# A change to a kernel

A Trainium2 kernel in raw Bass. Each change is traced through the code before it is run; then its result is given, and at the end why.

## The inputs

From the reference program:

~~~python
D_MODEL = 1024
BATCH = 1
SEQ = 256
DEPTH = 1
HEAD_DIM = 64
N_Q_HEADS = D_MODEL // HEAD_DIM
N_KV_HEADS = N_Q_HEADS // 4
Q_PER_KV = N_Q_HEADS // N_KV_HEADS
ATTN_WIDTH = N_Q_HEADS * HEAD_DIM
KV_WIDTH = N_KV_HEADS * HEAD_DIM
WINDOW = 128
ATTN_BLOCK = 128
ROPE_THETA = 10000.0
CONV_WIDTH = D_MODEL
CONV_KERNEL = 3
N_BRANCH = 2
IN_WIDTH = ATTN_WIDTH + 2 * KV_WIDTH + 3 * CONV_WIDTH + N_BRANCH * D_MODEL
N_EXPERTS = 32
TOP_K = 4
D_FF = D_MODEL
SWIGLU_LIMIT = 7.0
SWIGLU_ALPHA = 1.702
MOE_BLOCK = 128
RMS_EPS = 1e-5
kernel_name = "hybrid_swa_shortconv_moe_block"
_drawn_inputs = setup_inputs
def setup_inputs(seed: int = 0) -> dict:
    key = jax.random.key(seed)
    ks = jax.random.split(key, 20)
    f32 = jnp.float32
    nrm = lambda k, shape, s: jax.random.normal(k, shape, f32) * s
    L = DEPTH
    return {
        "x": nrm(ks[0], (BATCH, SEQ, D_MODEL), 1.0),
        "g_mix": 1.0 + nrm(ks[1], (L, D_MODEL), 0.02),
        "w_in": nrm(ks[2], (L, D_MODEL, IN_WIDTH), D_MODEL ** -0.5),
        "b_in": nrm(ks[3], (L, IN_WIDTH), 0.02),
        "sinks": nrm(ks[4], (L, N_Q_HEADS), 0.5),
        "w_conv": nrm(ks[5], (L, CONV_KERNEL, CONV_WIDTH), CONV_KERNEL ** -0.5),
        "w_attn_o": nrm(ks[6], (L, ATTN_WIDTH, D_MODEL), ATTN_WIDTH ** -0.5),
        "w_conv_o": nrm(ks[7], (L, CONV_WIDTH, D_MODEL), CONV_WIDTH ** -0.5),
        "w_out": nrm(ks[8], (L, D_MODEL, D_MODEL), D_MODEL ** -0.5),
        "g_ffn": 1.0 + nrm(ks[9], (L, D_MODEL), 0.02),
        "w_router": nrm(ks[10], (L, D_MODEL, N_EXPERTS), D_MODEL ** -0.5),
        "b_router": nrm(ks[11], (L, N_EXPERTS), 0.01),
        "w_gate": nrm(ks[12], (L, N_EXPERTS, D_MODEL, D_FF), D_MODEL ** -0.5),
        "b_gate": nrm(ks[13], (L, N_EXPERTS, D_FF), 0.02),
        "w_up": nrm(ks[14], (L, N_EXPERTS, D_MODEL, D_FF), D_MODEL ** -0.5),
        "b_up": nrm(ks[15], (L, N_EXPERTS, D_FF), 0.02),
        "w_down": nrm(ks[16], (L, N_EXPERTS, D_FF, D_MODEL), D_FF ** -0.5),
        "b_down": nrm(ks[17], (L, N_EXPERTS, D_MODEL), 0.02),
        "g_final": 1.0 + nrm(ks[18], (D_MODEL,), 0.02),
    }
def setup_inputs(seed=0):
    import zlib
    import numpy as np
    out = dict(_drawn_inputs(seed))
    spreads = {}
    factors = {'sinks': 4.911, 'b_gate': 6.776, 'b_up': 8.0, 'b_down': 6.53, 'g_final': 2.902}
    for name, (base, spread) in spreads.items():
        noise = np.random.default_rng([zlib.crc32(name.encode()), seed]).standard_normal(out[name].shape)
        drawn = base * np.exp(spread * noise) if base else spread * noise
        out[name] = __import__('jax').numpy.asarray(drawn.astype(out[name].dtype))
    for name, factor in factors.items():
        out[name] = (out[name] * factor).astype(out[name].dtype)
    return out
~~~

## The kernel

This version passes the check below. Parts that the changes do not touch are left out, as marked.

~~~python
from contextlib import ExitStack
import concourse.bass as bass
import numpy as np
from concourse import mybir
F32 = mybir.dt.float32
F32R = mybir.dt.float32r
BF16 = mybir.dt.bfloat16
I32 = mybir.dt.int32
U32 = mybir.dt.uint32
ALU = mybir.AluOpType
ACT = mybir.ActivationFunctionType
AX = mybir.AxisListType
P = 128
D = 1024
KB = D // P
T = 256
TT = T // P
HD = 64
NQ = D // HD
NKV = NQ // 4
NE = 32
TOPK = 4
EPS = 1e-5
LIMIT, ALPHA = 7.0, 1.702
CW = 64
CAP = 64
NJ = T * TOPK // CAP - 1
NK = T // CAP - 1
NEVER = 999.0
MASKED = -3.0e38
PW = 256
NIN = 6 * NKV + 2
NP1 = NIN + 12
RING1 = 3
RUN = 4
RUNS = KB // RUN
RING = 32 // RUN
AREAS = RUN // 2
PHYS = [2, 3, 4, 5, 1, 0, 6, 7]
EP = 3 * RUNS
UNROLL = 4
assert EP * UNROLL % RING == 0 and NE % UNROLL == 0
C_ID, C_TRI, C_ONE, C_M0, C_M1 = 0, 128, 256, 384, 512
C_IOTA = 768
C_COS, C_SIN = 832, 1088
C_COL = 1344
C_UP = 1346
C_W = 1410
def shape_constants():
    c = np.zeros((P, C_W), np.float32)
    p = np.arange(P)
    c[:, C_ID:C_ID + P] = np.eye(P)
    c[:, C_TRI:C_TRI + P] = p[:, None] < p[None, :]
    c[:, C_ONE:C_ONE + P] = 1.0
    c[:, C_M0:C_M0 + P] = np.where(p[None, :] <= p[:, None], 0.0, MASKED)
    dist = p[:, None] + P - np.arange(2 * P)[None, :]
    c[:, C_M1:C_M1 + 2 * P] = np.where((dist >= 0) & (dist < P), 0.0, MASKED)
    c[:, C_IOTA:C_IOTA + CW] = np.where(np.arange(CW) < CAP, np.arange(CW), -5 * T)
    half = HD // 2
    inv = np.float32(10000.0) ** (-np.arange(half, dtype=np.float32) / np.float32(half))
    ang = np.arange(T, dtype=np.float32)[None, :] * inv[p % half][:, None]
    c[:, C_COS:C_COS + T] = np.cos(ang)
    c[:, C_SIN:C_SIN + T] = np.sin(ang) * np.where(p % HD < half, -1.0, 1.0)[:, None]
    c[:, C_COL] = p
    c[:, C_UP:C_UP + CW] = np.arange(CW)
    c[:, C_COL + 1] = -0.5
    return c
class Steps:
    def __init__(self, eng, sem):
        self.eng, self.sem, self.n, self.base = eng, sem, 0, 0
    def link(self, ins):
        ins.then_inc(self.sem, 1)
        self.n += 1
        self.eng.wait_ge(self.sem, self.base + self.n)
    def begin_loop(self, i, per_turn):
        self.at, self.per_turn, self.before = self.n, per_turn, self.base
        self.base = self.before + i * per_turn
    def end_loop(self, turns):
        assert self.n - self.at == self.per_turn, (self.n - self.at, self.per_turn)
        self.base = self.before
        self.n = self.at + self.per_turn * turns
def hybrid_block(nc, A, out):
    ctx = ExitStack()
    with ctx:
        def sb(name, shape, dt=F32):
            return ctx.enter_context(nc.sbuf_tensor(name, shape, dt))
        def sem(name):
            return ctx.enter_context(nc.semaphore(name))
        ring_at = -(-nc.sbuf_base // 32) * 32
        ring = sb("ring", [P, RING, RUN * D])
        cst = sb("cst", [P, C_W])
        xres = sb("xres", [P, TT, D])
        normed_at = -(-nc.sbuf_base // 32) * 32
        normed = sb("normed", [P, TT, D])
        ph1_at = -(-nc.sbuf_base // 32) * 32
        h2b = sb("h2b", [P, 3, TT, D], BF16)
        mt_at = -(-nc.sbuf_base // 32) * 32
        mt = sb("mt", [P, KB, T])
        gbc = sb("gbc", [P, D])
        wr = sb("wr", [P, KB, NE])
        brow = sb("brow", [33, 2 * D])
        work = sb("work", [P, 5120])
        params = sb("params", [84, P])
        parT = sb("parT", [P, 84])
        snk = sb("snk", [P, NQ])
        brt = sb("brt", [P, NE])
        small = sb("small", [P, 64])
        G = sb("G", [P, TT, CW], BF16)
        tri16 = sb("tri16", [P, 2 * P], BF16)
        pos = sb("pos", [P, TT, NE + 1])
# ... lines 111 to 114 left out
        novt = sb("novt", [P, 1], I32)
        psum = ctx.enter_context(nc.psum_tensor("psum", [P, 8, 512], F32))
        def slot(s):
            return ring[:, s // AREAS, (s % AREAS) * KB * PW:(s % AREAS + 1) * KB * PW]
        def parts(name, at, shape):
            return nc.alloc_sbuf_tensor_at(name, shape, F32R, offset=at)
        def at_slot(s):
            return ring_at + s * KB * PW * 4
# ... lines 123 to 133 left out
        V = ph1[:, 512:1024].rearrange("p (a c) -> p a c", a=TT)
# ... lines 135 to 144 left out
        S = work[:, 256:512]
        xe = work[:, 512:1024].rearrange("p (k c) -> p k c", k=KB)
        gm = work[:, 1024:1536]
        sg = work[:, 1536:2048]
        uc = work[:, 2048:2560]
        act = work[:, 2560:3072]
        act_runs = act.rearrange("p (h i r) -> p h i r", i=P, r=RUN)
        aT = work[:, 3072:3584].rearrange("p (k c) -> p k c", k=KB)
        bdn = work[0:NE, 2560:3584]
        ysb = work[:, 3584:4096]
        onehot = work[:, 4096:4352].rearrange("p (t k e) -> p t k e", t=TT, k=TOPK)
        lg = work[:, 4352:4416].rearrange("p (t e) -> p t e", t=TT)
        top8 = work[:, 4416:4432].rearrange("p (t k) -> p t k", t=TT)
        topf = work[:, 4432:4448].rearrange("p (t k) -> p t k", t=TT)
        topw = work[:, 4448:4456].rearrange("p (t k) -> p t k", t=TT)
        tops = work[:, 4456:4458]
        topi = sb("topi", [P, TT, 8], U32)
        more = work[:, 4608:4608 + NK * NE]
        bv = ph1[:, 2688:2688 + PW]
# ... lines 164 to 170 left out
        eid = sb("eid", [1, NJ], I32)
        ident, tri, ones = cst[:, C_ID:C_ID + P], cst[:, C_TRI:C_TRI + P], cst[:, C_ONE:C_ONE + P]
        iota = cst[:, C_IOTA:C_IOTA + CW]
        count_up = cst[:, C_UP:C_UP + CW]
        g1T, bT, wcT = parT[:, 0:8], parT[:, 8:60], parT[:, 60:84]
        piece_full = [sem(f"piece_full{s}") for s in range(RING1)]
        slot_full = [sem(f"slot_full{s}") for s in range(RING)]
        weights_used = sem("weights_used")
        x_in, par_in, cst_in, small_in = sem("x_in"), sem("par_in"), sem("cst_in"), sem("small_in")
        bias_full = [sem("bias_full0"), sem("bias_full1")]
        dve_step, act_step, pool_step = sem("dve_step"), sem("act_step"), sem("pool_step")
        ssq_ready, ms_ready, rstd_ready, normed_ready = (sem("ssq_ready"), sem("ms_ready"), sem("rstd_ready"),
                                                         sem("normed_ready"))
        par_turned, par_ready, x_turned, hT_ready = sem("par_turned"), sem("par_ready"), sem("x_turned"), sem("hT_ready")
        blocks_done = sem("blocks_done")
        wH_ready = sem("wH_ready")
        wL0_ready, wL1_ready = sem("wL0_ready"), sem("wL1_ready")
        hH_ready, zH_ready, zL_ready, aH_ready = sem("hH_ready"), sem("zH_ready"), sem("zL_ready"), sem("aH_ready")
        msum_ready, mH_ready = sem("msum_ready"), sem("mH_ready")
# ... lines 190 to 196 left out
        pT_turned, pT_ready, o_ready = sem("pT_turned"), sem("pT_ready"), sem("o_ready")
# ... lines 198 to 202 left out
        nov_ready, wgt_ready, wT_turned, wT_ready = (sem("nov_ready"), sem("wgt_ready"), sem("wT_turned"),
                                                     sem("wT_ready"))
        G_ready, Gw_ready, gathered, xe_ready = sem("G_ready"), sem("Gw_ready"), sem("gathered"), sem("xe_ready")
# ... lines 206 to 208 left out
        ov_pe, ov_dve = sem("ov_pe"), sem("ov_dve")
        bdn_in = sem("bdn_in")
        gfin_in, x2_ready, out_ready, out_done = sem("gfin_in"), sem("x2_ready"), sem("out_ready"), sem("out_done")
        def pieces(w):
            return w.rearrange("(k p) n -> p k n", p=P)
# ... lines 214 to 216 left out
        KCOL, VCOL = D // PW, D // PW + 1
        first = (D + 512) // PW
        CB, CC, CX, GA, GC = (first + 4 * n for n in range(5))
        body_cols = [0, CC, CX, CB, GA, GC]
        def phys(r):
            return PHYS[r]
        block = ctx.enter_context(nc.Block())
        @block.sync
        def _(sp):
            def load1(s, src):
                sp.dma_start(slot(s).rearrange("p (k n) -> p k n", k=KB), src).then_inc(piece_full[s], 16)
            sp.dma_start(xres[:, :, :], A["x"][0].rearrange("(t p) d -> p t d", p=P)).then_inc(x_in, 16)
            load1(0, w_in[:, :, KCOL * PW:(KCOL + 1) * PW])
            load1(1, w_in[:, :, VCOL * PW:(VCOL + 1) * PW])
            load1(2, w_in[:, :, 0:PW])
            def slot_split(n):
                sp.wait_ge(wL0_ready, n + (1 - RING1))
                sp.wait_ge(wL1_ready, n + (1 - RING1))
            ahead = [(0, 1), (0, 2), (0, 3), (0, 4), (0, 5), (1, 0)]
            with sp.Fori(0, NKV - 1) as i:
                for at, (later, c) in enumerate(ahead):
                    slot_split(i * 6 + (3 + at))
                    load1((3 + at) % RING1, w_in[:, :, bass.ds(i * PW + (body_cols[c] + later) * PW, PW)])
            n = NIN - 5
            tail = [w_in[:, :, (body_cols[c] + NKV - 1) * PW:(body_cols[c] + NKV) * PW] for c in range(1, 6)]
            tail += [w[:, :, i * PW:(i + 1) * PW] for i in range(NKV) for w in (w_co, w_ao)]
            tail += [w_o[:, :, i * PW:(i + 1) * PW] for i in range(NKV)]
            for src in tail:
                slot_split(n)
                load1(n % RING1, src)
                n += 1
            def load_bias(e, par):
                for m, name in enumerate(("b_up", "b_gate")):
                    sp.dma_start(brow[32 * par:32 * par + 1, m * D:(m + 1) * D],
                                 A[name][0, bass.ds(e, 1), :]).then_inc(bias_full[par], 16)
            def load_expert(e, c, wait):
                for r in range(EP):
                    s = phys((c * EP + r) % RING)
                    wait(r, s)
                    src = experts[r // RUNS][bass.ds(e, 1), :, r % RUNS, :, :]
                    sp.dma_start(ring[:, s, :], src.rearrange("a p r n -> p (a r n)")).then_inc(slot_full[s], 16)
            def expert_turn(it, first):
                for c in range(UNROLL):
                    if not (first and c < 2):
                        sp.wait_ge(weights_used, it * (UNROLL * EP) + ((c - 2) * EP + 2 * RUNS))
                    load_bias(it * UNROLL + c, c % 2)
                    def wait(r, s):
                        p = c * EP + r
                        if not (first and p < RING):
                            sp.wait_ge(weights_used, it * (UNROLL * EP) + (p + 1 - RING))
                        else:
                            for area in range(s * AREAS, (s + 1) * AREAS):
                                if area < RING1:
                                    slot_split(max(n for n in range(NP1) if n % RING1 == area) + RING1)
                                elif area < 12:
                                    sp.wait_ge(blocks_done, 2 * (NIN + 2 * NKV))
                                    sp.wait_ge(merged_ready, NKV)
                                else:
                                    sp.wait_ge(blocks_done, 2 * NP1)
                    load_expert(it * UNROLL + c, c, wait)
            expert_turn(0, True)
            with sp.Fori(1, NE // UNROLL) as it:
                expert_turn(it, False)
            sp.wait_ge(nov_ready, 1)
            nov = sp.value_load(novt[0:1, 0:1], min_val=0, max_val=NJ)
            with sp.If(nov > 0):
                sp.wait_ge(ov_dve, 3)
                with sp.Fori(0, nov) as j:
                    sp.wait_ge(scattered, j + (NE + 1))
                    e = sp.value_load(eid[0:1, bass.ds(j, 1)], min_val=0, max_val=NE - 1)
                    load_bias(e, 0)
                    load_expert(e, 0, lambda r, s: None)
            sp.wait_ge(out_ready, 2)
            sp.dma_start(out[0].rearrange("(t p) d -> p t d", p=P), normed[:, :, :]).then_inc(out_done, 16)
            sp.wait_ge(out_done, 16)
        @block.tensor
        def _(pe):
            def bank(b, lo=0, n=512):
                return psum[:, b, lo:lo + n]
            def project_T(b, n, par, src):
                high, low = src
                for m in range(2):
                    pe.wait_ge((wL0_ready, wL1_ready)[m], n + 1)
                    for k in range(KB):
                        for w, x in ((wH, low), (wH, high), (wL, high)):
                            mm = pe.matmul(bank(b, m * T, T), w[:, par, m, k, :], x[:, k, :],
                                           start=(k == 0 and x is low), stop=(k == KB - 1 and w is wL))
                    mm.then_inc(blocks_done, 1)
            def project(b, n, par, src):
                high, low = src
                pe.wait_ge(wL0_ready, n + 1)
                pe.wait_ge(wL1_ready, n + 1)
                for t in range(TT):
                    for k in range(KB):
                        for x, w in ((low, wH), (high, wH), (high, wL)):
                            mm = pe.matmul(bank(b, t * PW, PW).rearrange("p (m n) -> p m n", m=2),
                                           x[:, k, t * P:(t + 1) * P], w[:, par, :, k, :],
                                           start=(k == 0 and x is low), stop=(k == KB - 1 and w is wL))
                mm.then_inc(blocks_done, 2)
            def turn_normed(done):
                for k in range(KB):
                    for t in range(TT):
                        tr = pe.transpose(bank(3 + k // 2, (k % 2) * T + t * P, P), normed[:, t, k * P:(k + 1) * P], ident)
                    if k % 2:
                        tr.then_inc(done, 1)
# ... lines 322 to 330 left out
            with pe.Fori(0, NKV) as i:
# ... lines 332 to 362 left out
                for kb in range(2):
                    for h in range(2):
                        mm = pe.matmul(o[64 * h:64 * h + 64, :, 1, :], vcur[:, kb, :],
                                       pT[:, 4 + 2 * h + kb:4 + 2 * h + kb + 5:4, :], start=(kb == 0), stop=(kb == 1),
                                       tile_position=(0, 64 * h))
                mm.then_inc(o_ready, 1)
                pe.wait_ge(z_ready, i + 1)
                pe.wait_ge(gates_ready, i * 2 + 2)
            n = NIN
            for i in range(NKV):
                for src in ((zH, zL), (aH, aL)):
                    if n >= NIN + 3:
                        pe.wait_ge(branch_read, n - NIN - 2)
                    if i == 0 and src[0] is zH:
                        pe.wait_ge(zL_ready, NKV)
                    elif i == 0:
                        pe.wait_ge(bank6_read, NKV + 1)
                    project_T(n % 3, n, n % 2, src)
                    n += 1
            pe.wait_ge(merged_ready, NKV)
            for i in range(NKV):
                if i == 3:
# ... lines 385 to 401 left out
            pe.matmul(bank(7, 128, NE), one16, Mb[:, 0, :], start=True, stop=False)
            pe.matmul(bank(7, 128, NE), one16, Mb[:, 1, :], start=False, stop=True).then_inc(ranks_ready, 1)
            def gather(nth):
                pe.wait_ge(G_ready, nth + 1)
                for k in range(KB):
                    for t in range(TT):
                        for part in range(3):
                            mm = pe.matmul(bank(6, k * CW, CW), h2b[:, part, t, k * P:(k + 1) * P], G[:, t, :],
                                           start=(t == 0 and part == 0), stop=(t == TT - 1 and part == 2))
                mm.then_inc(gathered, 1)
            def wide(b, src, c, first_r, uses, bias):
                if bias is not None:
                    par, m = bias
                    for h in range(2):
                        pe.matmul(psum[64 * h:64 * h + 64, b, :], cst[32 * par:32 * par + 1, C_ONE:C_ONE + CW],
                                  brow[32 * par:32 * par + 1, m * D + h * 512:m * D + (h + 1) * 512],
                                  start=True, stop=False, tile_position=(32 * par, 64 * h))
                for r in range(first_r, first_r + RUNS):
                    s = phys((c * EP + r) % RING)
                    pe.wait_ge(slot_full[s], uses(c * EP + r))
                    w = ring[:, s, :].rearrange("p (k n) -> p k n", k=RUN)
                    for k2 in range(RUN):
                        k = RUN * (r % RUNS) + k2
                        for h in range(2):
                            mm = pe.matmul(psum[64 * h:64 * h + 64, b, :], src[:, k, :], w[:, k2, h * 512:(h + 1) * 512],
                                           start=(bias is None and k == 0), stop=(k == KB - 1),
                                           tile_position=(0, 64 * h))
                    mm.then_inc(weights_used, 1)
            def scatter(nth, chunk):
                pe.wait_ge(ysb_ready, chunk + 1)
                pe.wait_ge(S_ready, chunk + 1)
                for t in range(TT):
                    for h in range(2):
                        mm = pe.matmul(bank(2 * t + h), S[64 * h:64 * h + 64, t * P:(t + 1) * P],
                                       ysb[64 * h:64 * h + 64, :], start=False, stop=False, skip_group_check=True,
                                       tile_position=(64 * h, 0))
                mm.then_inc(scattered, 1)
            def turn_weights(j):
                pe.wait_ge(Gw_ready, j + 1)
                for t in range(TT):
                    tr = pe.transpose(bank(4, t * P, P), Gw[:, t, :, :].rearrange("p h c -> p (h c)"), ident)
                tr.then_inc(S_turned, 1)
            def turn_act(j):
                pe.wait_ge(act_ready, j + 1)
                for b in range(4):
                    tr = pe.transpose(bank(5, b * P, P), act_runs[:, b // RUN, :, b % RUN], ident)
                tr.then_inc(act_turned, 1)
# ... lines 449 to 453 left out
                tr = pe.transpose(psum[0:NE, 5, t * P:(t + 1) * P], wgt[:, t, 0:NE], ident)
            tr.then_inc(wT_turned, 1)
            pe.wait_ge(wT_ready, 1)
            pe.wait_ge(bdn_in, 16)
            pe.wait_ge(x1_ready, NKV)
            for t in range(TT):
                for h in range(2):
                    pe.matmul(bank(2 * t + h), wT[:, t * P:(t + 1) * P], bdn[:, h * 512:(h + 1) * 512], start=True,
                              stop=False, skip_group_check=True)
            with pe.Fori(0, NE // UNROLL) as it:
                def uses(p):
                    return it * (16 * UNROLL * EP // RING) + 16 * (p // RING + 1)
                for c in range(UNROLL):
                    j = it * UNROLL + c
                    pe.wait_ge(bias_full[c % 2], it * (32 * UNROLL // 2) + 32 * (c // 2 + 1))
                    pe.wait_ge(xe_ready, j + 1)
                    pe.wait_ge(S_ready, j + 1)
                    wide(4, xe, c, 0, uses, (c % 2, 0))
                    wide(5, xe, c, RUNS, uses, (c % 2, 1))
                    scatter(j, j)
                    gather(j + 1)
                    turn_act(j)
                    turn_weights(j)
                    pe.wait_ge(aT_ready, j + 1)
                    wide(7, aT, c, 2 * RUNS, uses, None)
            scatter(NE, NE)
            pe.wait_ge(nov_ready, 1)
            nov = pe.value_load(novt[0:1, 0:1], min_val=0, max_val=NJ)
            with pe.If(nov > 0):
# ... lines 483 to 487 left out
                mm.then_inc(ov_pe, 1)
                pe.wait_ge(ov_dve, 1)
                pe.matmul(psum[0:NE, 6, 300:301], tri[0:NE, 0:NE], ovn, start=True, stop=True).then_inc(ov_pe, 1)
                pe.wait_ge(ov_dve, 2)
                pe.matmul(psum[0:1, 6, 320:320 + NJ], cst[0:NE, C_COL:C_COL + 1], ovE, start=True, stop=True)
                for t in range(TT):
                    pe.matmul(bank(6, 352 + t * NJ, NJ), wT[:, t * P:(t + 1) * P], ovE, start=True, stop=True)
                for t in range(TT):
                    pe.matmul(bank(6, 352 + (2 + t) * NJ, NJ), posT[:, t * P:(t + 1) * P], ovE, start=True, stop=False)
                    mm = pe.matmul(bank(6, 352 + (2 + t) * NJ, NJ), ones[0:NE, :], ovK, start=False, stop=True)
                mm.then_inc(ov_pe, 1)
                with pe.Fori(0, nov) as j:
                    def uses(p):
                        return j * 16 + 16 * (NE * EP // RING + 1)
                    gather(j + (NE + 1))
                    pe.wait_ge(bias_full[0], j * 32 + 32 * (NE // 2 + 1))
                    pe.wait_ge(xe_ready, j + (NE + 2))
                    wide(4, xe, 0, 0, uses, (0, 0))
                    wide(5, xe, 0, RUNS, uses, (0, 1))
                    turn_act(j + NE)
                    turn_weights(j + NE)
                    pe.wait_ge(aT_ready, j + (NE + 1))
                    wide(7, aT, 0, 2 * RUNS, uses, None)
                    scatter(j + (NE + 1), j + (NE + 1))
        @block.scalar
        def _(act_e):
            act_e.dma_start(cst[:, :], A["constants"]).then_inc(cst_in, 16)
            act_e.dma_start(params[0:8, :], A["g_mix"][0].rearrange("(r c) -> r c", c=P)).then_inc(par_in, 16)
            act_e.dma_start(params[8:60, :], A["b_in"][0].rearrange("(r c) -> r c", c=P)).then_inc(par_in, 16)
# ... lines 517 to 522 left out
            def square_sums(col):
                for t in range(TT):
                    nc.scalar.activation(normed[:, t, :], xres[:, t, :], ACT.Square,
                                         accum_out=small[:, col + t:col + t + 1]).then_inc(ssq_ready, 1)
            def split_high(n, s, uses, par, fresh=False):
                act_e.wait_ge(piece_full[s], uses)
                for m in range(2):
                    if not fresh:
                        act_e.wait_ge(blocks_done, n * 2 + (m - 3))
                    nc.scalar.copy(wH[:, par, m, :, :],
                                   slot(s).rearrange("p (k n) -> p k n", k=KB)[:, :, m * P:(m + 1) * P],
                                   ).then_inc(wH_ready, 1)
            def split_high_in_turn(i, c):
                split_high(i * 6 + (2 + c), (2 + c) % RING1, i * 32 + 16 * ((2 + c) // RING1 + 1), c % 2)
# ... lines 537 to 557 left out
            with act_e.Fori(0, NKV) as i:
# ... lines 559 to 583 left out
                act_e.wait_ge(z_ready, i + 1)
                nc.scalar.copy(zH[:, bass.ds(i * 2, 2), :], ycv).then_inc(zH_ready, 1)
                for which, b, col, due in ((ga, 0, GA, 7), (gc, 1, GC, 8)):
                    act_e.wait_ge(blocks_done, i * 12 + 2 * due)
# ... lines 588 to 592 left out
                    if which is ga:
                        split_high_in_turn(i, 6)
                        act_e.wait_ge(pT_turned, i + 1)
                        nc.scalar.copy(pT[:, 0:4, :].rearrange("p n q -> p (n q)"), psum[:, 3, :]).then_inc(pT_ready, 1)
                        nc.scalar.copy(pT[:, 4:12, :].rearrange("p n q -> p (n q)"),
                                       psum[:, 4:6, :].rearrange("p b n -> p (b n)")).then_inc(pT_ready, 1)
                act_e.wait_ge(o_ready, i + 1)
                nc.scalar.copy(aH[:, bass.ds(i * 2, 2), :].rearrange("p m t -> p (m t)"),
                               psum[:, 6, :]).then_inc(aH_ready, 1)
                act_e.wait_ge(u_ready, i + 1)
            for n in range(NIN, NP1):
                if n + 1 < NP1:
                    split_high(n + 1, (n + 1) % RING1, 16 * ((n + 1) // RING1 + 1), (n + 1) % 2)
                i, second = (n - NIN) // 2, (n - NIN) % 2
                if second and i < NKV:
                    act_e.wait_ge(msum_ready, i + 1)
                    nc.scalar.copy(mH[:, 2 * i:2 * i + 2, :], raw).then_inc(mH_ready, 1)
            act_e.wait_ge(merged_ready, NKV)
            act_e.dma_start(bdn, A["b_down"][0]).then_inc(bdn_in, 16)
            act_e.wait_ge(x1_ready, NKV)
            square_sums(6)
            act_e.wait_ge(normed_ready, 4)
            for b in range(4):
                act_e.wait_ge(h2T_turned, b + 1)
                nc.scalar.copy(mt[:, 2 * b:2 * b + 2, :].rearrange("p k t -> p (k t)"), psum[:, 3 + b, :]).then_inc(h2T_ready, 1)
            nc.scalar.copy(h2b[:, 0, :, :], normed[:, :, :]).then_inc(part_ready, 1)
            act_e.dma_start(gbc[:, :], A["g_final"].rearrange("(a d) -> a d", a=1).partition_broadcast(P)).then_inc(gfin_in, 16)
            act_e.wait_ge(shifted_ready, 1)
            nc.scalar.activation(topw, topw, ACT.Exp).then_inc(topexp_ready, 1)
            act_e.wait_ge(rest_ready, 1)
            nc.scalar.copy(h2b[:, 1, :, :], normed[:, :, :]).then_inc(part_ready, 1)
            def take_gathered(nth):
                act_e.wait_ge(gathered, nth + 1)
                nc.scalar.copy(xe.rearrange("p k c -> p (k c)"), psum[:, 6, :]).then_inc(xe_ready, 1)
            def take_act(j):
                act_e.wait_ge(act_turned, j + 1)
                nc.scalar.copy(aT.rearrange("p (h b) c -> p b h c", h=2),
                               psum[:, 5, :].rearrange("p (b h c) -> p b h c", b=4, h=2)).then_inc(aT_ready, 1)
            def take_y(used):
                act_e.wait_ge(weights_used, used)
                nc.scalar.copy(ysb, psum[:, 7, :]).then_inc(ysb_ready, 1)
            def squash(j):
                act_e.wait_ge(gmin_ready, j + 1)
                nc.scalar.activation(sg, gm, ACT.Sigmoid, scale=ALPHA).then_inc(sig_ready, 1)
            act_e.wait_ge(ysb_ready, 1)
            take_gathered(0)
            act_e.wait_ge(wT_turned, 1)
            nc.scalar.copy(wT[:, :], psum[0:NE, 5, 0:256]).then_inc(wT_ready, 1)
            with act_e.Fori(0, NE // UNROLL) as it:
                for c in range(UNROLL):
# ... lines 643 to 646 left out
                    take_y(it * (UNROLL * EP) + (c + 1) * EP)
            act_e.wait_ge(nov_ready, 1)
            nov = act_e.value_load(novt[0:1, 0:1], min_val=0, max_val=NJ)
            with act_e.If(nov > 0):
# ... lines 651 to 658 left out
        def _(dve):
            v = nc.vector
            steps = Steps(dve, dve_step)
            def ms(col):
                v.tensor_scalar(small[:, col + 2:col + 4], small[:, col:col + 2], 1.0 / D, EPS, ALU.mult,
                                ALU.add).then_inc(ms_ready, 1)
            def rotate(dst):
                for quarter in range(4):
                    a, b = 32 * quarter, 32 * (quarter ^ 1)
                    ins = v.tensor_copy(swp[a:a + 32, :, :], raw[b:b + 32, :, :])
                steps.link(ins)
                cos = cst[:, C_COS:C_COS + T].unsqueeze(1).broadcast_to([P, 2, T])
                sin = cst[:, C_SIN:C_SIN + T].unsqueeze(1).broadcast_to([P, 2, T])
                v.tensor_tensor(dst, raw, cos, ALU.mult)
                steps.link(v.tensor_tensor(swp, swp, sin, ALU.mult))
                v.tensor_tensor(dst, dst, swp, ALU.add).then_inc(rotated, 1)
            def split_low(n, par):
                dve.wait_ge(wH_ready, n * 2 + 2)
                s = (n if isinstance(n, int) else par[0]) % RING1
                p2 = n % 2 if isinstance(n, int) else par[1]
                v.tensor_tensor(wL[:, p2, 1, :, :], slot(s).rearrange("p (k n) -> p k n", k=KB)[:, :, P:2 * P],
                                wH[:, p2, 1, :, :].bitcast(F32), ALU.subtract).then_inc(wL1_ready, 1)
            def split_low_in_turn(i, c):
                split_low(i * 6 + (2 + c), (2 + c, c % 2))
            dve.wait_ge(cst_in, 16)
            v.memset(u[:, :, 0:2], 0.0)
            v.memset(pos[:, :, NE:NE + 1], NEVER)
            v.memset(wgt[:, :, NE:NE + 1], 0.0)
            steps.link(v.tensor_copy(tri16[:, :], cst[:, C_TRI:C_TRI + 2 * P]))
            dve.wait_ge(ssq_ready, 2)
            ms(0)
            dve.wait_ge(rstd_ready, 1)
            for t in range(TT):
                v.tensor_scalar(normed[:, t, :], xres[:, t, :], small[:, 4 + t:5 + t], None, ALU.mult).then_inc(normed_ready, 1)
            dve.wait_ge(par_turned, 1)
            v.tensor_copy(parT[:, :], psum[:, 7, 0:84]).then_inc(par_ready, 1)
            dve.wait_ge(par_ready, 1)
            for k in range(KB):
                dve.wait_ge(hH_ready, 2 * (k // 2) + 2)
                v.scalar_tensor_tensor(hL[:, k, :], psum[:, 3 + k // 2, (k % 2) * T:(k % 2 + 1) * T], g1T[:, k:k + 1],
                                       hH[:, k, :].bitcast(F32), ALU.mult, ALU.subtract).then_inc(hT_ready, 1)
                if k == 1:
                    split_low(0, None)
# ... lines 702 to 709 left out
            with dve.Fori(0, NKV) as i:
# ... lines 711 to 728 left out
                v.tensor_tensor(small[:, 32:40].rearrange("p (t h) -> p t h", t=TT), sink, mx, ALU.subtract)
                v.tensor_scalar(small[:, 16:24], small[:, 8:16], -1.0, None, ALU.mult).then_inc(max_ready, 1)
                split_low_in_turn(i, 3)
                dve.wait_ge(blocks_done, i * 12 + 10)
# ... lines 733 to 750 left out
                v.tensor_tensor(s0, s0, small[:, 40:44].unsqueeze(2).broadcast_to([P, 4, P]), ALU.mult)
                v.tensor_tensor(s1, s1, small[:, 44:48].unsqueeze(2).broadcast_to([P, 4, T]), ALU.mult).then_inc(p_ready, 1)
                dve.wait_ge(blocks_done, i * 12 + 12)
                for b in range(2):
# ... lines 755 to 762 left out
                v.tensor_tensor(aL[:, bass.ds(i * 2, 2), :].rearrange("p m t -> p (m t)"), psum[:, 6, :],
                                aH[:, bass.ds(i * 2, 2), :].rearrange("p m t -> p (m t)").bitcast(F32),
                                ALU.subtract).then_inc(bank6_read, 1)
                dve.wait_ge(zL_ready, i + 1)
                steps.end_loop(NKV)
            dve.wait_ge(gates_ready, 2 * NKV)
            n = NIN
            flat = lambda x: x.rearrange("p m t -> p (m t)")
            for i in range(NKV):
# ... lines 772 to 775 left out
                    dve.wait_ge(blocks_done, 2 * (n + 1))
                    v.tensor_tensor(flat(tmp), psum[:, n % 3, :], flat(gate[:, 2 * i:2 * i + 2, :]), ALU.mult).then_inc(branch_read, 1)
                    n += 1
                dve.wait_ge(branch_read, 2 * (i + 1))
                v.tensor_tensor(raw, raw, swp, ALU.add).then_inc(msum_ready, 1)
                dve.wait_ge(mH_ready, i + 1)
                v.tensor_tensor(mL[:, 2 * i:2 * i + 2, :], raw, mH[:, 2 * i:2 * i + 2, :].bitcast(F32),
                                ALU.subtract).then_inc(merged_ready, 1)
            dve.wait_ge(merged_ready, NKV)
            v.memset(S, 0.0).then_inc(S_ready, 1)
            v.memset(ysb, 0.0).then_inc(ysb_ready, 1)
            for i in range(NKV):
                if n + 1 < NP1:
                    split_low(n + 1, None)
                dve.wait_ge(blocks_done, 2 * (n + 1))
                xs = xres[:, :, i * PW:(i + 1) * PW]
                v.tensor_tensor(xs, psum[:, n % 3, :].rearrange("p (t c) -> p t c", t=TT), xs, ALU.add).then_inc(x1_ready, 1)
                n += 1
            dve.wait_ge(ssq_ready, 4)
# ... lines 795 to 807 left out
            v.tensor_tensor(topw, top8[:, :, 0:TOPK], top8[:, :, 0:1].broadcast_to([P, TT, TOPK]),
                            ALU.subtract).then_inc(shifted_ready, 1)
            for t in range(TT):
                ins = v.max_index(topi[:, t, :], top8[:, t, :], lg[:, t, :])
# ... lines 812 to 836 left out
            def one_hot(nth, table, at):
                if not isinstance(nth, int):
                    dve.wait_ge(gathered, nth)
                for t in range(TT):
                    ins = v.tensor_scalar(G[:, t, :], iota, table[:, t, at], None, ALU.is_equal)
                ins.then_inc(G_ready, 1)
            def one_hot_weights(j, table, weights, at):
                for t in range(TT):
                    ins = v.tensor_scalar(Gw[:, t, :, :], iota.unsqueeze(1).broadcast_to([P, 2, CW]), table[:, t, at],
                                          weights[:, t, at], ALU.is_equal, ALU.mult)
                ins.then_inc(Gw_ready, 1)
            def swiglu(j, used):
                dve.wait_ge(weights_used, used + RUNS)
                v.tensor_scalar(uc, psum[:, 4, :], LIMIT, -LIMIT, ALU.min, ALU.max)
                dve.wait_ge(weights_used, used + 2 * RUNS)
                v.tensor_scalar(gm, psum[:, 5, :], LIMIT, None, ALU.min).then_inc(gmin_ready, 1)
                dve.wait_ge(gmin_ready, j + 1)
                v.scalar_tensor_tensor(uc, uc, 1.0, gm, ALU.add, ALU.mult)
                dve.wait_ge(sig_ready, j + 1)
                steps.link(v.tensor_copy(small[:, 60:61], small[:, 0:1]))
                v.tensor_tensor(act, uc, sg, ALU.mult).then_inc(act_ready, 1)
            def take_weights(j):
                dve.wait_ge(S_turned, j + 1)
                v.tensor_copy(S, psum[:, 4, 0:256]).then_inc(S_ready, 1)
# ... lines 861 to 877 left out
            with dve.If(nov > 0):
# ... lines 879 to 900 left out
                with dve.Fori(0, nov) as j:
# ... lines 902 to 906 left out
                    steps.base = steps.before
            dve.wait_ge(scattered, nov + (NE + 1))
            for t in range(TT):
                ins = v.tensor_tensor(xres[:, t, :], psum[:, 2 * t:2 * t + 2, :].rearrange("p h n -> p (h n)"), xres[:, t, :], ALU.add)
# ... lines 911 to 919 left out
        def _(pool):
            g = nc.gpsimd
            def rstd(nth, col):
                pool.wait_ge(ms_ready, nth)
                g.tensor_tensor(small[:, col + 4:col + 6], small[:, col + 2:col + 4],
                                cst[:, C_COL + 1:C_COL + 2].broadcast_to([P, 2]), ALU.pow).then_inc(rstd_ready, 1)
            g.memset(kz, 0.0).then_inc(kz_ready, 1)
            pool.wait_ge(cst_in, 16)
            rstd(1, 0)
            def split_low(n, s, par):
                pool.wait_ge(wH_ready, n * 2 + 1)
                g.tensor_tensor(wL[:, par, 0, :, :], slot(s).rearrange("p (k n) -> p k n", k=KB)[:, :, 0:P],
                                wH[:, par, 0, :, :].bitcast(F32), ALU.subtract).then_inc(wL0_ready, 1)
            for n in range(3):
                split_low(n, n, n % 2)
            with pool.Fori(0, NKV) as i:
                for c in range(1, 7):
                    split_low(i * 6 + (2 + c), (2 + c) % RING1, c % 2)
                    if c == 2:
                        pool.wait_ge(bank6_read, i + 1)
                        g.tensor_copy(vcur, V[:, :, bass.ds(i * HD, HD)]).then_inc(vcur_ready, 1)
                    if c == 5:
                        pool.wait_ge(zH_ready, i + 1)
                        g.tensor_tensor(zL[:, bass.ds(i * 2, 2), :], ycv, zH[:, bass.ds(i * 2, 2), :].bitcast(F32),
                                        ALU.subtract).then_inc(zL_ready, 1)
            for n in range(NIN + 1, NP1):
                split_low(n, n % RING1, n % 2)
            rstd(2, 6)
            pool.wait_ge(part_ready, 1)
            pool.wait_ge(h2T_turned, 4)
            g.tensor_tensor(normed[:, :, :], normed[:, :, :], h2b[:, 0, :, :], ALU.subtract).then_inc(rest_ready, 1)
            pool.wait_ge(part_ready, 2)
            pool.wait_ge(rest_ready, 1)
            g.tensor_tensor(h2b[:, 2, :, :], normed[:, :, :], h2b[:, 1, :, :], ALU.subtract).then_inc(part_ready, 1)
            rstd(3, 48)
_INS = ["x", "g_mix", "w_in", "b_in", "sinks", "w_conv", "w_attn_o", "w_conv_o", "w_out", "g_ffn", "w_router", "b_router",
        "w_gate", "b_gate", "w_up", "b_up", "w_down", "b_down", "g_final"]
def kernel(**inputs):
    import concourse.bacc as _bacc
    from concourse.bass_utils import run_bass_kernel_spmd as _run
    nc = _bacc.Bacc("TRN2", target_bir_lowering=False, num_devices=1)
    arrays, args = {}, {}
    given = {name: np.ascontiguousarray(inputs[name]) for name in _INS}
    given["constants"] = shape_constants()
    for name, a in given.items():
        arrays[f"in_{name}"] = a
        args[name] = nc.dram_tensor(f"in_{name}", a.shape, mybir.dt.from_np(a.dtype), kind="ExternalInput").ap()
    out = nc.dram_tensor("out_0", (1, T, D), F32, kind="ExternalOutput").ap()
# ... lines 968 to 971 left out
~~~

## The check

Each version is built for the chip and then run in the instruction-level simulator with its race detector on. The run must end, and the outputs must be finite and agree with the reference within bounds. A version can fail by a data race, a semaphore race, a deadlock, NaN or inf, wrong values, a read of memory that it has not written, or a refusal by the build. The simulator fills memory that was never written with NaN and refuses most reads of bytes that still belong to an earlier tile.

## Change 1, to the kernel above

~~~diff
--- before.py
+++ after.py
@@ -45,7 +45,8 @@
 C_COS, C_SIN = 832, 1088
 C_COL = 1344
 C_UP = 1346
-C_W = 1410
+C_SEL = 1410
+C_W = 1442
 def shape_constants():
     c = np.zeros((P, C_W), np.float32)
     p = np.arange(P)
@@ -64,6 +65,7 @@
     c[:, C_COL] = p
     c[:, C_UP:C_UP + CW] = np.arange(CW)
     c[:, C_COL + 1] = -0.5
+    c[:, C_SEL:C_SEL + NE] = p[:, None] % NE == np.arange(NE)[None, :]
     return c
 class Steps:
     def __init__(self, eng, sem):
@@ -98,7 +100,9 @@
         mt = sb("mt", [P, KB, T])
         gbc = sb("gbc", [P, D])
         wr = sb("wr", [P, KB, NE])
-        brow = sb("brow", [33, 2 * D])
+        bias3 = sb("bias3", [3 * NE, 2, D], BF16)
+        pick = sb("pick", [3 * NE, NE], BF16)
+        chosen = sb("chosen", [3 * NE, CW], BF16)
         work = sb("work", [P, 5120])
         params = sb("params", [84, P])
         parT = sb("parT", [P, 84])
@@ -151,6 +155,7 @@
         act_runs = act.rearrange("p (h i r) -> p h i r", i=P, r=RUN)
         aT = work[:, 3072:3584].rearrange("p (k c) -> p k c", k=KB)
         bdn = work[0:NE, 2560:3584]
+        bias = work[0:3 * NE, 0:2048].rearrange("p (m n) -> p m n", m=2)
         ysb = work[:, 3584:4096]
         onehot = work[:, 4096:4352].rearrange("p (t k e) -> p t k e", t=TT, k=TOPK)
         lg = work[:, 4352:4416].rearrange("p (t e) -> p t e", t=TT)
@@ -177,7 +182,8 @@
         slot_full = [sem(f"slot_full{s}") for s in range(RING)]
         weights_used = sem("weights_used")
         x_in, par_in, cst_in, small_in = sem("x_in"), sem("par_in"), sem("cst_in"), sem("small_in")
-        bias_full = [sem("bias_full0"), sem("bias_full1")]
+        picked, pick_ready = sem("picked"), sem("pick_ready")
+        bias_in, bias_cut, bias_rest = sem("bias_in"), sem("bias_cut"), sem("bias_rest")
         dve_step, act_step, pool_step = sem("dve_step"), sem("act_step"), sem("pool_step")
         ssq_ready, ms_ready, rstd_ready, normed_ready = (sem("ssq_ready"), sem("ms_ready"), sem("rstd_ready"),
                                                          sem("normed_ready"))
@@ -241,14 +247,15 @@
             tail = [w_in[:, :, (body_cols[c] + NKV - 1) * PW:(body_cols[c] + NKV) * PW] for c in range(1, 6)]
             tail += [w[:, :, i * PW:(i + 1) * PW] for i in range(NKV) for w in (w_co, w_ao)]
             tail += [w_o[:, :, i * PW:(i + 1) * PW] for i in range(NKV)]
-            for src in tail:
+            for nth, src in enumerate(tail):
+                if nth == 7:
+                    sp.wait_ge(o_ready, NKV)
+                    for m, name in enumerate(("b_up", "b_gate")):
+                        for part in range(3):
+                            sp.dma_start(bias[part * NE:(part + 1) * NE, m, :], A[name][0]).then_inc(bias_in, 16)
                 slot_split(n)
                 load1(n % RING1, src)
                 n += 1
-            def load_bias(e, par):
-                for m, name in enumerate(("b_up", "b_gate")):
-                    sp.dma_start(brow[32 * par:32 * par + 1, m * D:(m + 1) * D],
-                                 A[name][0, bass.ds(e, 1), :]).then_inc(bias_full[par], 16)
             def load_expert(e, c, wait):
                 for r in range(EP):
                     s = phys((c * EP + r) % RING)
@@ -257,9 +264,6 @@
                     sp.dma_start(ring[:, s, :], src.rearrange("a p r n -> p (a r n)")).then_inc(slot_full[s], 16)
             def expert_turn(it, first):
                 for c in range(UNROLL):
-                    if not (first and c < 2):
-                        sp.wait_ge(weights_used, it * (UNROLL * EP) + ((c - 2) * EP + 2 * RUNS))
-                    load_bias(it * UNROLL + c, c % 2)
                     def wait(r, s):
                         p = c * EP + r
                         if not (first and p < RING):
@@ -284,7 +288,6 @@
                 with sp.Fori(0, nov) as j:
                     sp.wait_ge(scattered, j + (NE + 1))
                     e = sp.value_load(eid[0:1, bass.ds(j, 1)], min_val=0, max_val=NE - 1)
-                    load_bias(e, 0)
                     load_expert(e, 0, lambda r, s: None)
             sp.wait_ge(out_ready, 2)
             sp.dma_start(out[0].rearrange("(t p) d -> p t d", p=P), normed[:, :, :]).then_inc(out_done, 16)
@@ -409,13 +412,11 @@
                             mm = pe.matmul(bank(6, k * CW, CW), h2b[:, part, t, k * P:(k + 1) * P], G[:, t, :],
                                            start=(t == 0 and part == 0), stop=(t == TT - 1 and part == 2))
                 mm.then_inc(gathered, 1)
-            def wide(b, src, c, first_r, uses, bias):
-                if bias is not None:
-                    par, m = bias
+            def wide(b, src, c, first_r, uses, bias_of):
+                if bias_of is not None:
                     for h in range(2):
-                        pe.matmul(psum[64 * h:64 * h + 64, b, :], cst[32 * par:32 * par + 1, C_ONE:C_ONE + CW],
-                                  brow[32 * par:32 * par + 1, m * D + h * 512:m * D + (h + 1) * 512],
-                                  start=True, stop=False, tile_position=(32 * par, 64 * h))
+                        pe.matmul(psum[64 * h:64 * h + 64, b, :], chosen[:, :], bias3[:, bias_of, h * 512:(h + 1) * 512],
+                                  start=True, stop=False, tile_position=(0, 64 * h))
                 for r in range(first_r, first_r + RUNS):
                     s = phys((c * EP + r) % RING)
                     pe.wait_ge(slot_full[s], uses(c * EP + r))
@@ -424,7 +425,7 @@
                         k = RUN * (r % RUNS) + k2
                         for h in range(2):
                             mm = pe.matmul(psum[64 * h:64 * h + 64, b, :], src[:, k, :], w[:, k2, h * 512:(h + 1) * 512],
-                                           start=(bias is None and k == 0), stop=(k == KB - 1),
+                                           start=(bias_of is None and k == 0), stop=(k == KB - 1),
                                            tile_position=(0, 64 * h))
                     mm.then_inc(weights_used, 1)
             def scatter(nth, chunk):
@@ -460,16 +461,17 @@
                 for h in range(2):
                     pe.matmul(bank(2 * t + h), wT[:, t * P:(t + 1) * P], bdn[:, h * 512:(h + 1) * 512], start=True,
                               stop=False, skip_group_check=True)
+            pe.wait_ge(bias_rest, 2)
             with pe.Fori(0, NE // UNROLL) as it:
                 def uses(p):
                     return it * (16 * UNROLL * EP // RING) + 16 * (p // RING + 1)
                 for c in range(UNROLL):
                     j = it * UNROLL + c
-                    pe.wait_ge(bias_full[c % 2], it * (32 * UNROLL // 2) + 32 * (c // 2 + 1))
                     pe.wait_ge(xe_ready, j + 1)
                     pe.wait_ge(S_ready, j + 1)
-                    wide(4, xe, c, 0, uses, (c % 2, 0))
-                    wide(5, xe, c, RUNS, uses, (c % 2, 1))
+                    pe.wait_ge(picked, j + 1)
+                    wide(4, xe, c, 0, uses, 0)
+                    wide(5, xe, c, RUNS, uses, 1)
                     scatter(j, j)
                     gather(j + 1)
                     turn_act(j)
@@ -500,10 +502,10 @@
                     def uses(p):
                         return j * 16 + 16 * (NE * EP // RING + 1)
                     gather(j + (NE + 1))
-                    pe.wait_ge(bias_full[0], j * 32 + 32 * (NE // 2 + 1))
                     pe.wait_ge(xe_ready, j + (NE + 2))
-                    wide(4, xe, 0, 0, uses, (0, 0))
-                    wide(5, xe, 0, RUNS, uses, (0, 1))
+                    pe.wait_ge(picked, j + (NE + 1))
+                    wide(4, xe, 0, 0, uses, 0)
+                    wide(5, xe, 0, RUNS, uses, 1)
                     turn_act(j + NE)
                     turn_weights(j + NE)
                     pe.wait_ge(aT_ready, j + (NE + 1))
@@ -601,6 +603,12 @@
                                psum[:, 6, :]).then_inc(aH_ready, 1)
                 act_e.wait_ge(u_ready, i + 1)
             for n in range(NIN, NP1):
+                if n == NIN + 2:
+                    act_e.wait_ge(bias_in, 16 * 6)
+                    nc.scalar.copy(bias3[:, :, :], bias).then_inc(bias_cut, 1)
+                if n == NIN + 6:
+                    act_e.wait_ge(bias_rest, 1)
+                    nc.scalar.copy(bias3[0:2 * NE, :, :], bias[0:2 * NE]).then_inc(bias_cut, 1)
                 if n + 1 < NP1:
                     split_high(n + 1, (n + 1) % RING1, 16 * ((n + 1) // RING1 + 1), (n + 1) % 2)
                 i, second = (n - NIN) // 2, (n - NIN) % 2
@@ -684,6 +692,7 @@
             v.memset(u[:, :, 0:2], 0.0)
             v.memset(pos[:, :, NE:NE + 1], NEVER)
             v.memset(wgt[:, :, NE:NE + 1], 0.0)
+            v.tensor_copy(pick[:, :], cst[0:3 * NE, C_SEL:C_SEL + NE]).then_inc(pick_ready, 1)
             steps.link(v.tensor_copy(tri16[:, :], cst[:, C_TRI:C_TRI + 2 * P]))
             dve.wait_ge(ssq_ready, 2)
             ms(0)
@@ -782,6 +791,7 @@
                 v.tensor_tensor(mL[:, 2 * i:2 * i + 2, :], raw, mH[:, 2 * i:2 * i + 2, :].bitcast(F32),
                                 ALU.subtract).then_inc(merged_ready, 1)
             dve.wait_ge(merged_ready, NKV)
+            dve.wait_ge(bias_rest, 2)
             v.memset(S, 0.0).then_inc(S_ready, 1)
             v.memset(ysb, 0.0).then_inc(ysb_ready, 1)
             for i in range(NKV):
@@ -944,6 +954,13 @@
                                         ALU.subtract).then_inc(zL_ready, 1)
             for n in range(NIN + 1, NP1):
                 split_low(n, n % RING1, n % 2)
+                if n == NIN + 4:
+                    pool.wait_ge(bias_cut, 1)
+                    g.tensor_tensor(bias[0:2 * NE], bias[0:2 * NE], bias3[0:2 * NE, :, :], ALU.subtract).then_inc(bias_rest, 1)
+                if n == NIN + 9:
+                    pool.wait_ge(bias_cut, 2)
+                    pool.wait_ge(bias_rest, 1)
+                    g.tensor_tensor(bias3[0:NE, :, :], bias[0:NE], bias3[0:NE, :, :], ALU.subtract).then_inc(bias_rest, 1)
             rstd(2, 6)
             pool.wait_ge(part_ready, 1)
             pool.wait_ge(h2T_turned, 4)
@@ -951,6 +968,19 @@
             pool.wait_ge(part_ready, 2)
             pool.wait_ge(rest_ready, 1)
             g.tensor_tensor(h2b[:, 2, :, :], normed[:, :, :], h2b[:, 1, :, :], ALU.subtract).then_inc(part_ready, 1)
+            def choose(e, nth):
+                pool.wait_ge(gathered, nth)
+                g.tensor_copy(chosen[:, :], pick[:, bass.ds(e, 1)].broadcast_to([3 * NE, CW])).then_inc(picked, 1)
+            pool.wait_ge(pick_ready, 1)
+            with pool.Fori(0, NE) as j:
+                choose(j, j + 1)
+            pool.wait_ge(nov_ready, 1)
+            nov = pool.value_load(novt[0:1, 0:1], min_val=0, max_val=NJ)
+            with pool.If(nov > 0):
+                pool.wait_ge(ov_dve, 3)
+                with pool.Fori(0, nov) as j:
+                    e = pool.value_load(eid[0:1, bass.ds(j, 1)], min_val=0, max_val=NE - 1)
+                    choose(e, j + (NE + 2))
             rstd(3, 48)
 _INS = ["x", "g_mix", "w_in", "b_in", "sinks", "w_conv", "w_attn_o", "w_conv_o", "w_out", "g_ffn", "w_router", "b_router",
         "w_gate", "b_gate", "w_up", "b_up", "w_down", "b_down", "g_final"]
~~~

### Trace

1. The hunks in order.
- Constants: `C_SEL = 1410`, `C_W = 1442`; `cst` grows by 32 columns holding `p % NE == e`.
- Buffers: `brow` [33, 2048] F32 goes; `bias3` [96, 2, 1024] BF16, `pick` [96, 32] BF16 and `chosen` [96, 64] BF16 come. `bias` is a view of `work[0:96, 0:2048]`.
- Semaphores: `bias_full` goes; `picked`, `pick_ready`, `bias_in`, `bias_cut`, `bias_rest` come.
- SP: six bias DMAs before tail item 7; `load_bias` and its `weights_used` waits go.
- PE: `wide` uses a K=96 BF16 matmul; waits `bias_rest` 2 and `picked`.
- ACT: two copies into `bias3`, at n == NIN+2 and NIN+6.
- DVE: `pick` copy; a `bias_rest` 2 wait before the memsets of `S` and `ysb`.
- Pool: two subtractions and the `choose` loops.

2. Space. `brow` took 8192 bytes per partition. `bias3` takes 4096, `pick` 64, `chosen` 128, and `cst` grows 128. The sum falls by about 3.7 KiB. The `at` offsets are computed from `nc.sbuf_base`, so they move along; `cst` grows 128 bytes, a multiple of 32. Space closes.

3. The three-part split. ACT copies `bias` to BF16 on 96 partitions: all hold part H. Pool computes `bias[0:64] - bias3[0:64]` into `bias[0:64]`: residual R1. ACT copies R1 to `bias3[0:64]` as BF16: M. Pool computes `bias[0:32] - bias3[0:32]` into `bias3[0:32]`: L. Result: rows 0–31 L, 32–63 M, 64–95 H. The sum is the bias to about 24 bits. `chosen` row p is 1 where p % 32 == e, so the K=96 product sums L+M+H of expert e. Values are right.

4. Which values does `work[0:96, 0:2048]` hold when the DMAs land? The DMA comes after `sp.wait_ge(o_ready, NKV)` and before tail item 7. The known views above `ph1` are at `ph1[...]`, whose definition is left out. `raw`, `swp`, `tmp`, `pT`, `s0`, `s1`, `ycv`, `vcur`, `kz` are defined in omitted lines. The passing code places `V = ph1[:, 512:1024]`, `bv = ph1[:, 2688:...]`; `ph1_at` is the start of `h2b`, so `ph1` views lie over `h2b` and up (h2b is 12288 bytes = 3072 floats, so 2688+256 = 2944 fits within `h2b`). The branch-phase tenants of `work` are not shown. `S = work[:, 256:512]` is memset only after `merged_ready` NKV, which hints that work columns 256–511, and `ysb` at 3584–4095, hold phase-1 tenants until the merge. That could be harmful to `bias` if those tenants are `raw`, `swp` or `gate`.
The wait chosen is `o_ready` NKV. It says the PE has finished reading `pT` and `vcur`, so tenants such as scores or `pT` are finished. Whether columns 0–2047 hold only these is not visible; the definitions fall in omitted lines 123–144.

5. Which other accesses could still be in flight after `o_ready` reaches 4? SP does not pass tail item 7 before `slot_split` of earlier items. Items 0–4 are w_in pieces, 5 and 6 are w_co 0 and w_ao 0; item n index is NIN-5+nth, so before nth 7 the SP has run `slot_split(NIN+1)`, meaning `wL0_ready` and `wL1_ready` at NIN+1-2 = NIN-1. The DVE's `split_low` for n = NIN-2 is done. The final iteration's score writers `s0`, `s1` finish before PE transposes them, before `o_ready`. ACT copies of `pT` precede it. Conv tenants: `ycv` is read by Pool at c == 5 (`zL`), and by ACT for `zH`. PE waits `z_ready` after `o_ready`; `z_ready` is waited for by ACT before `pT` copies, since ACT waits `z_ready` at the top of the gates part. Pool's read of `ycv` is tied to `split_low(i*6+7)`, c == 5, then the `zL` op before c == 6, whose n = i*6+8, that is 26 = NIN for i = 3. `wL0_ready` waited at NIN-1 = 25 covers n up to 24, which is c == 4. So Pool's last `zL` read of `ycv` is not covered by `slot_split(NIN+1)`.

6. Does that race? It matters only if `ycv` lies in `work` columns 0–2047. The location is omitted. The order visible: `ACT` does `zH` then gates with due 7; `split_high_in_turn(i,6)` and `pT` copies, then PE's o matmuls. Pool's `zL` waits `zH_ready`, and nothing ahead of that turn's o matmuls waits for its `zL_ready` or a later Pool increment, so it is not ordered before `o_ready`. DVE at the end of each turn does `dve.wait_ge(zL_ready, i + 1)` after `bank6_read`, which follows `o_ready`. Whether `ycv` shares is the open question. `raw` and `swp` in the branch phase are tested below.

7. Correct the counting of SP waits: NIN = 26, n at nth 0 is 21, nth 7 has n = 28. Before nth 7 the last `slot_split` is for n = 27: waits `wL0_ready` >= 27 + (1-3) = 25 on both. This agrees with step 5. Nothing more is proved about n = 25 (c == 5 of turn 3), so `o_ready` is the effective guard.

8. Deadlock on SP? `o_ready` 4 needs PE turn 3, which needs pieces up to n = 25 or so, body of turn 3 through `blocks_done` 12 per turn: n up to 2+24-1 = 25, plus split of n = 26 (c == 6). Pieces loaded before nth 7 are n up to 27. All are issued. No cycle.

9. ACT at n = 28 waits `bias_in` 96. The iteration n = 27 has already run `split_high(28)`, needing piece 28. SP issues the six biases before piece 28, so `bias_in` arrives. ACT copies, `bias_cut` 1, then `split_high(29)`. At n = 32 ACT waits `bias_rest` 1. Pool's op for it follows `split_low(30)` (NIN+4), needing `wH_ready` 61; ACT gives that in its iteration n = 29. Fine. Pool at n = 35 (NIN+9) waits `bias_cut` 2, given by ACT at n = 32. `split_high(35)` is in ACT iteration 34. Fine. The Pool loop runs n = 27..37, so both points are reached.

10. The DVE waits `bias_rest` 2 after `merged_ready`, before the four `x1` merges. Pool must reach n = 35 first: `split_low(35)` needs `wH_ready` 71, from ACT's `split_high(35)`, which waits `blocks_done >= 2*35 + m - 3` = 67 and 68 and piece 35. PE `blocks_done` 68 means block 33 finished. PE has blocks 26–33 in the branch phase, so 34 blocks give 68. Is block 34 needed? No. Piece 35: SP `slot_split(35)` waits both `wL0_ready` and `wL1_ready` >= 33, meaning pieces through 32 split. DVE's `split_low` for branches n+1 runs inside the merge loop (omitted lines 772–775): it presumably reaches n+1 = 34 at n = 33. PE block 33 needs `wL` of 33 and `branch_read` = 33-28 = 5. The DVE has completed all branch turns at that point. ACT at iteration n = 33 needs `msum_ready` 4, given by DVE; `mH_ready` given before `merged_ready`. ACT iteration 34 gives `split_high(35)` with `blocks_done` 68. No dependence on DVE's work after the wait. But `slot_split(35)` is satisfied, so piece 35 loads. No deadlock.

11. Does bias data in `work` collide with the later owners? `S` 256–511, `xe` 512–1023, `gm` 1024–1535 and `sg` 1536–2047 lie inside. DVE's `S` memset waits `bias_rest` 2; ACT's `xe` comes after G_ready. `normed` and `mt` are elsewhere. The `bdn` load at 2560–3583 waits `merged_ready`, outside columns 0–2047. Closed by `dve.wait_ge(bias_rest, 2)`.

12. Pool operands: F32 minus BF16 to F32, then to BF16; both SBUF, all starting at partition 0. The ACT copy covers 96 partitions from 0. The DMA targets start at 0, 32, 64. `bias_in` is only waited at its total 96, so the shared semaphore is sound. The `bias_rest` wait of 1 on Pool before its second op orders its own output; `bias_cut` 2 orders ACT's write. `bias_rest` increments have one producer.

13. Matmul: stationary `chosen[:, :]` [96, 64] BF16, moving [96, 512] BF16, output partitions 64h..64h+63 in one bank, fp32. `tile_position=(0, 64*h)` with K = 96 rows from 0 matches the start partition. The following matmuls use K = 128 F32R with the same position, and `start=True` clears the same quadrants. Closed.

14. `choose` against the PE's reads. `chosen` for j is written after `gathered >= j+1`. `gather(j+1)` on PE is issued after `wide(5)` of j, and matmuls complete in program order, so `gathered` j+2 covers reads of `chosen` by expert j. Pool's write of j+1 waits `gathered` j+2. First trip: `gathered` 1 from `gather(0)`, before the loop. Last: j = 31 waits 32. PE waits `picked` j+1 before `wide`. In the overflow loop, `choose` nth = NE+2+j = 34+j; `gather(j+33)` yields `gathered` 34+j, and it follows earlier `wide` reads; PE waits `picked` 33+j. Counts agree.

15. Pool reads `eid` after `ov_dve` 3, the same guard SP used. `pick[:, bass.ds(e, 1)]` broadcast is a dynamic column read; `pick_ready` guards it. `cst_in` precedes the DVE's copy. `rstd(3, 48)` now runs after the Pool loops and after the If; its `ms_ready` 3 comes from DVE after the final scatter, so no cycle. Pool's `nov_ready` wait: produced by DVE before PE's loop end. Does `value_load` on Pool of `novt` come after `nov_ready`? Yes.

16. SP's removed waits: `weights_used` in `expert_turn` guarded only `brow`. The ring waits stay. In the overflow loop `slot_full` counts are unchanged, and `scattered` remains.

17. The open point is the location of branch-phase tenants. DVE's branch loop uses `tmp`, `raw`, `swp`, `gate[:, ...]`, and `zH`, `aH`, `mH` run during i = 0..3. `gate`, `zH/zL`, `aH/aL`, `mH/mL` are large: [P, 8, 256] F32 each is 2048 columns, and several fit the ring or `mt`/`normed`. The ring's areas 3 to 11 wait on `blocks_done` 2*(NIN+2*NKV) and `merged_ready`, so the gates and z/a tenants lie in the ring. `raw` and `swp` are 512 columns each, in `ph1` or `work`. The old code waited `merged_ready` for `S`, which would be needed if its columns held branch data, or only for earlier tenants. The wait choice `o_ready` suggests the low part of `work` holds score and `pT` data, but this is not provable.

18. Weighing. Protocol, counts, values and operand rules close. The riskiest new access is the DMA into `work[0:96, 0:2048]` against unseen phase-1 tenants; `sp.wait_ge(o_ready, NKV)` closes it for score and `pT` data. If `ycv` or `raw` lie there, the failure is a data race. No printed line establishes such an overlap, so the forecast is a pass with that reservation.

Verdict before the run: it passes the check (chance of passing: 66 in 100).

### Result

The version passed the check. It also gave the right result on a Trainium2 chip.

## Why change 1 passed

A near version deadlocked:

~~~text
DeadlockException: Deadlock detected!
simulate(): machine quiescent with 42 timeline(s) still parked — deadlock:
  core 0 I-133: parked on SemWait { wait: SyncWait { sync_type: semaphore, id: 156, ant_name: Some("pT_ready"), wait_mode: sem_ge_imm, wait_value: Some(8), wait_reg: None }, receive_overhead_ns: 0 }
  core 0 I-2918: parked on SemWait { wait: SyncWait { sync_type: semaphore, id: 133, ant_name: Some("wH_ready"), wait_mode: sem_ge_reg, wait_value: None, wait_reg: Some("DVE_tmp_2915") }, receive_overhead_ns: 7 }
[cut]
~~~

From that version to this one:

~~~diff
--- before.py
+++ after.py
@@ -248,10 +248,10 @@
             tail += [w[:, :, i * PW:(i + 1) * PW] for i in range(NKV) for w in (w_co, w_ao)]
             tail += [w_o[:, :, i * PW:(i + 1) * PW] for i in range(NKV)]
-            sp.wait_ge(pT_ready, 2 * NKV)
-            sp.wait_ge(o_ready, NKV)
-            for m, name in enumerate(("b_up", "b_gate")):
-                for part in range(3):
-                    sp.dma_start(bias[part * NE:(part + 1) * NE, m, :], A[name][0]).then_inc(bias_in, 16)
-            for src in tail:
+            for nth, src in enumerate(tail):
+                if nth == 7:
+                    sp.wait_ge(o_ready, NKV)
+                    for m, name in enumerate(("b_up", "b_gate")):
+                        for part in range(3):
+                            sp.dma_start(bias[part * NE:(part + 1) * NE, m, :], A[name][0]).then_inc(bias_in, 16)
                 slot_split(n)
                 load1(n % RING1, src)
@@ -604,8 +604,8 @@
                 act_e.wait_ge(u_ready, i + 1)
             for n in range(NIN, NP1):
-                if n == NIN + 1:
+                if n == NIN + 2:
                     act_e.wait_ge(bias_in, 16 * 6)
                     nc.scalar.copy(bias3[:, :, :], bias).then_inc(bias_cut, 1)
-                if n == NIN + 5:
+                if n == NIN + 6:
                     act_e.wait_ge(bias_rest, 1)
                     nc.scalar.copy(bias3[0:2 * NE, :, :], bias[0:2 * NE]).then_inc(bias_cut, 1)
@@ -955,8 +955,8 @@
             for n in range(NIN + 1, NP1):
                 split_low(n, n % RING1, n % 2)
-                if n == NIN + 3:
+                if n == NIN + 4:
                     pool.wait_ge(bias_cut, 1)
                     g.tensor_tensor(bias[0:2 * NE], bias[0:2 * NE], bias3[0:2 * NE, :, :], ALU.subtract).then_inc(bias_rest, 1)
-                if n == NIN + 7:
+                if n == NIN + 9:
                     pool.wait_ge(bias_cut, 2)
                     pool.wait_ge(bias_rest, 1)
~~~

The easiest break is the SP queue's new wait on turn-3 work. The passing code puts it at `if nth == 7:`, where n = 28.

SP's Fori loads pieces 3 to 20. The tail starts at 21, so pieces 21 to 27 are issued before `sp.wait_ge(o_ready, NKV)`. The `slot_split(27)` ahead of it asks for only 25 low splits. The last turn splits at most piece 26 (`split_high_in_turn(i, 6)`, 18 + 8), so `o_ready` can reach 4.

The near version waited for `pT_ready` 8 and `o_ready` 4 before any tail load. `pT_ready` rises twice a turn, and its last two increments follow the split of piece 26, which SP had not loaded. The message shows a wait parked on `pT_ready` 8, likely SP's, and a DVE wait on `wH_ready`. The rule is in-order waiting on one queue, read from the code and confirmed by the message.

Downstream, ACT waits for `bias_in` at n = 28 after its split of piece 28, whose load follows the bias DMAs. DVE holds its `S` memset behind `dve.wait_ge(bias_rest, 2)`.

The trace in hindsight. The forecast was right. Step 8 decided it: pieces through 27 are issued before the wait, and turn 3 needs at most 26.

Step 13 is false where it says "the following matmuls use K = 128 F32R": `xe` is a view of `work` and `w` of `ring`, both F32 by `sb`'s default. The conclusion stands.

The other counts recompute correctly, among them 25 for `slot_split(27)`, 71 for `split_low(35)`, and 34 + j for the overflow `choose`.

Steps 4, 6, 17 and 18 rested on left-out tenant definitions; step 17's ring placement was a guess. Steps 10 and 15 also leaned on left-out DVE lines. The clean run settles the `ycv` and `raw` doubt for the simulator. The chip run shows a right result, not freedom from every race.

To carry over. When a load queue gains a wait for a phase to finish, count the last piece that phase consumes and check that the same queue issues it before the wait.
